# A change to a kernel

A Trainium2 kernel in Tile for eight cores. Each change is traced through the code before it is run; then its result is given, and at the end why.

## The inputs

From the reference program:

~~~python
D_MODEL = 1024
BATCH = 1
SEQ = 1024
DEPTH = 1
N_MIXERS = 3
N_POOL_LAYERS = len(range(0, DEPTH, N_MIXERS))
N_SC_LAYERS = len(range(1, DEPTH, N_MIXERS))
N_CF_LAYERS = len(range(2, DEPTH, N_MIXERS))
POOL_WINDOWS = (2, 4, 8, 16)
N_POOL_GROUPS = len(POOL_WINDOWS)
POOL_GROUP_DIM = D_MODEL // N_POOL_GROUPS
MAX_POOL = max(POOL_WINDOWS)
SHORT_CONV_WIDTH = 3
CONFORMER_KERNEL = 31
N_EXPERTS = 32
TOP_K = 4
EXPERT_DIM = D_MODEL
SWIGLU_LIMIT = 7.0
SWIGLU_ALPHA = 1.702
EXPERT_BLOCK = 128
DEEPNORM_ALPHA = (2.0 * DEPTH) ** 0.25
DEEPNORM_BETA = (8.0 * DEPTH) ** -0.25
LN_EPS = 1e-5
kernel_name = "hybrid_pool_shortconv_conformer_moe_deepnorm"
_drawn_inputs = setup_float32
def setup_float32(seed: int = 0) -> dict:
    key = jax.random.key(0)
    keys = iter(jax.random.split(key, 32))
    def nrm(shape, scale):
        return scale * jax.random.normal(next(keys), shape, jnp.float32)
    d, f = D_MODEL, EXPERT_DIM
    return {
        "x": nrm((BATCH, SEQ, d), 1.0),
        "pool_w": nrm((N_POOL_LAYERS, N_POOL_GROUPS, POOL_GROUP_DIM, POOL_GROUP_DIM),
                      DEEPNORM_BETA * POOL_GROUP_DIM ** -0.5),
        "pool_scale": 1.0 + nrm((N_POOL_LAYERS, d), 0.1),
        "sc_w_in": nrm((N_SC_LAYERS, d, 3 * d), d ** -0.5),
        "sc_conv_w": nrm((N_SC_LAYERS, SHORT_CONV_WIDTH, d), SHORT_CONV_WIDTH ** -0.5),
        "sc_w_out": nrm((N_SC_LAYERS, d, d), DEEPNORM_BETA * d ** -0.5),
        "cf_w_in": nrm((N_CF_LAYERS, d, 2 * d), d ** -0.5),
        "cf_b_in": nrm((N_CF_LAYERS, 2 * d), 0.02),
        "cf_dw_w": nrm((N_CF_LAYERS, CONFORMER_KERNEL, d), CONFORMER_KERNEL ** -0.5),
        "cf_dw_b": nrm((N_CF_LAYERS, d), 0.02),
        "cf_ln_g": 1.0 + nrm((N_CF_LAYERS, d), 0.02),
        "cf_ln_b": nrm((N_CF_LAYERS, d), 0.02),
        "cf_w_out": nrm((N_CF_LAYERS, d, d), DEEPNORM_BETA * d ** -0.5),
        "cf_b_out": nrm((N_CF_LAYERS, d), 0.02),
        "mix_ln_g": 1.0 + nrm((DEPTH, d), 0.02),
        "mix_ln_b": nrm((DEPTH, d), 0.02),
        "router_w": nrm((DEPTH, d, N_EXPERTS), d ** -0.5),
        "router_b": nrm((DEPTH, N_EXPERTS), 0.01),
        "moe_w_gu": nrm((DEPTH, N_EXPERTS, d, 2 * f), d ** -0.5),
        "moe_b_gu": nrm((DEPTH, N_EXPERTS, 2 * f), 0.02),
        "moe_w_dn": nrm((DEPTH, N_EXPERTS, f, d), DEEPNORM_BETA * f ** -0.5),
        "moe_b_dn": nrm((DEPTH, N_EXPERTS, d), 0.02),
        "ffn_ln_g": 1.0 + nrm((DEPTH, d), 0.02),
        "ffn_ln_b": nrm((DEPTH, d), 0.02),
    }
def setup_float32(seed=0):
    import zlib
    import numpy as np
    out = dict(_drawn_inputs(seed))
    spreads = {}
    factors = {'router_b': 3.529,
     'moe_b_gu': 8.0,
     'moe_b_dn': 6.427,
     'ffn_ln_g': 2.813,
     'ffn_ln_b': 2.909}
    for name, (base, spread) in spreads.items():
        noise = np.random.default_rng([zlib.crc32(name.encode()), seed]).standard_normal(out[name].shape)
        drawn = base * np.exp(spread * noise) if base else spread * noise
        out[name] = jnp.asarray(drawn.astype(out[name].dtype))
    for name, factor in factors.items():
        out[name] = (out[name] * factor).astype(out[name].dtype)
    return out
def setup_inputs():
    return {k: jnp.asarray(v).astype(jnp.bfloat16) for k, v in setup_float32(0).items()}
~~~

## The kernel

This version passes the check below.

~~~python
import numpy as np
import ml_dtypes
import concourse.bass as bass
from concourse import mybir
from concourse.libnrt import PhysicalAddress
from concourse.replica_groups import get_dma_mask_from_physical, logical_to_physical_core_id
BF = mybir.dt.bfloat16
F32 = mybir.dt.float32
I32 = mybir.dt.int32
U32 = mybir.dt.uint32
A = mybir.AluOpType
ACT = mybir.ActivationFunctionType
AX = mybir.AxisListType
ALPHA = 2.0 ** 0.25
EPS = 1e-5 / (ALPHA * ALPHA)
W = 256
EARLY_PIECES = 6
WARM0 = 8
WARM = 5
GROUPS = [list(range(8))]
CUTS = (0, 4, 8)
def input_shard_spec():
    ax = ("core_a", "core_b", "hbm")
    return {
        "moe_w_gu": (None, ax, None, None),
        "moe_b_gu": (None, ax, None),
        "moe_w_dn": (None, ax, None, None),
    }
def _band_tables():
    own = np.zeros((8, 128, 4, 128), np.float32)
    halo = np.zeros((8, 16, 4, 128), np.float32)
    s = np.arange(128)[:, None]
    q = np.arange(128)[None, :]
    for r in range(8):
        for g, w in enumerate((2, 4, 8, 16)):
            cnt = np.minimum(r * 128 + q + 1, w).astype(np.float32)
            own[r, :, g] = ((q - s >= 0) & (q - s < w)) / cnt - (q == s)
            if r:
                d = q + 16 - np.arange(16)[:, None]
                halo[r, :, g] = ((d >= 0) & (d < w)) / cnt
    return (own.reshape(8, 128, 512).astype(ml_dtypes.bfloat16),
            halo.reshape(8, 16, 512).astype(ml_dtypes.bfloat16))
def _consts():
    i = np.arange(128)
    c = np.zeros((128, 320), np.float32)
    c[:, :128] = np.eye(128)
    c[:, 128:256] = i[:, None] < i[None, :]
    c[:, 256:288] = np.arange(32)[None]
    c[:, 288:320] = np.arange(1, 33)[None]
    return c.astype(ml_dtypes.bfloat16)
def kernel(tc, ins, outs):
    nc = tc.nc
    out = outs[0]
    V, S, P, T, Y = nc.vector, nc.scalar, nc.gpsimd, nc.tensor, nc.sync
    x = ins["x"][0]
    band_own, band_halo = _band_tables()
    band = nc.inline_tensor(band_own, name="band")
    bandh = nc.inline_tensor(band_halo, name="bandh")
    cst = nc.inline_tensor(_consts(), name="cst")
    selt = nc.inline_tensor(np.repeat(np.eye(3), 128, axis=1).astype(ml_dtypes.bfloat16), name="selt")
    pid = Y.partition_id()
    with (
        tc.sbuf_pool(name="per", bufs=1) as per,
        tc.sbuf_pool(name="wts", bufs=17) as wts,
        tc.sbuf_pool(name="act", bufs=2) as act,
        tc.psum_pool(name="ps", bufs=2) as ps,
    ):
        early_cm = tc.sbuf_pool(name="early", bufs=1)
        early = early_cm.__enter__()
        gub = [ps.tile([128, 2, W], F32, name=f"gub{i}", bufs=1) for i in range(2)]
        turn = [0]
        def bank(tag, shape, dt=F32):
            if tag == "gu":
                turn[0] ^= 1
                v = gub[turn[0]][:].rearrange("p a b -> p (a b)")[:, 0:int(np.prod(shape[1:]))]
                if len(shape) == 3:
                    v = v.rearrange("p (a b) -> p a b", a=shape[1])
                elif len(shape) == 4:
                    v = v.rearrange("p (a b c) -> p a b c", a=shape[1], b=shape[2])
                return v
            return ps.tile(shape, dt, name=tag + "_t", tag=tag)
        xall = [per.tile([128, 8, 512], BF, name=f"xall{h}") for h in range(2)]
        posl = per.tile([128, 8, 4], BF, name="posl")
        recv = [per.tile([128, 8, 32, 8], BF, name=f"recv{e}") for e in range(3)]
        parts = list(zip(CUTS, CUTS[1:]))
        recv3 = [per.tile([128, 8, 32, b - a], BF, name=f"recv3_{a}") for a, b in parts]
        xo = early.tile([128, 1024], BF, name="xo")
        halo = early.tile([16, 1024], BF, name="halo")
        bt = early.tile([128, 4, 128], BF, name="bt")
        bth = early.tile([16, 4, 128], BF, name="bth")
        con = per.tile([128, 320], BF, name="con")
        wp = early.tile([128, 4, 2, 256], BF, name="wp")
        wr = early.tile([128, 8, 32], BF, name="wr")
        scb = early.tile([128, 4, 256], BF, name="scb")
        rmg = early.tile([1, 1024], BF, name="rmg")
        rmb = early.tile([1, 1024], BF, name="rmb")
        rb1 = early.tile([1, 32], BF, name="rb1")
        rows2 = per.tile([33, 1024], BF, name="rows2")
        bdn = per.tile([32, 1024], BF, name="bdn")
        bgu = per.tile([32, 256], BF, name="bgu")
        S.dma_start(out=scb[:].rearrange("p g e -> p (g e)"), in_=ins["pool_scale"][0:1, :].to_broadcast([128, 1024]))
        S.dma_start(out=rmg[:], in_=ins["mix_ln_g"][0:1, :])
        S.dma_start(out=rmb[:], in_=ins["mix_ln_b"][0:1, :])
        S.dma_start(out=con[:], in_=cst[:, :])
        Y.dma_start(out=xo[:], in_=x[bass.ds(pid * 128, 128), :])
        Y.dma_start(out=bt[:], in_=band[bass.ds(pid, 1)].rearrange("o p (g t) -> (o p) g t", g=4))
        hoff = ((pid + 7) % 8) * 128 + 112
        Y.dma_start(out=halo[:], in_=x[bass.ds(hoff, 16), :])
        Y.dma_start(out=bth[:], in_=bandh[bass.ds(pid, 1)].rearrange("o p (g t) -> (o p) g t", g=4))
        for h in range(2):
            Y.dma_start(out=wp[:, 2 * h:2 * h + 2], in_=ins["pool_w"][0, 2 * h:2 * h + 2].rearrange("g (k p) e -> p g k e", p=128))
        P.dma_start(out=rb1[:], in_=ins["router_b"][0:1, :])
        P.dma_start(out=wr[:], in_=ins["router_w"][0].rearrange("(k p) e -> p k e", p=128))
        P.dma_start(out=bgu[:], in_=ins["moe_b_gu"][0].rearrange("e (f c) -> (e f) c", c=256))
        P.dma_start(out=bdn[:], in_=ins["moe_b_dn"][0])
        P.dma_start(out=rows2[0:1, :], in_=ins["ffn_ln_g"][0:1, :])
        P.dma_start(out=rows2[32:33, :], in_=ins["ffn_ln_b"][0:1, :])
        wgu = [[None] * 8 for _ in range(4)]
        wdn = [[None] * 4 for _ in range(4)]
        todo = [(e, n, q) for e in range(4) for n in (0, 1) for q in range(8 if n == 0 else 4)]
        def stream(k, after=None):
            for _ in range(min(k, len(todo))):
                e, n, q = todo.pop(0)
                src = ins[("moe_w_gu", "moe_w_dn")[n]][0, e].rearrange("(k p) f -> p k f", p=128)
                w = wts.tile([128, 4, 512], BF, name="wch", tag="w")
                i = Y.dma_start(out=w[:], in_=src[:, q % 2 * 4:q % 2 * 4 + 4, q // 2 * 512:(q // 2 + 1) * 512])
                if after is not None:
                    tc.add_manual_dep(i.ins, after.ins.name,
                                      mybir.DependencyInfo(mybir.DependencyClass.Sync, mybir.DependencyReason.DATA),
                                      reason="the exchange takes the DMA engines first")
                    after = None
                (wgu, wdn)[n][e][q] = w
        stream(EARLY_PIECES)
        ident = con[:, 0:128]
        tri = con[:, 128:256]
        iota0 = con[:, 256:288]
        iota1 = con[:, 288:320]
        mg = early.tile([128, 1024], BF, name="mg")
        mb = early.tile([128, 1024], BF, name="mb")
        fg = per.tile([128, 1024], BF, name="fg")
        fb = per.tile([128, 1024], BF, name="fb")
        hid = [[per.tile([128, 8, W], BF, name=f"hid{i}{j}") for j in range(3)] for i in range(2)]
        yb = [ps.tile([128, 2, W], F32, name=f"yb{i}", bufs=1) for i in range(2)]
        epst = per.tile([128, 1], F32, name="epst")
        dum = per.tile([128, 1], F32, name="dum")
        ones1 = per.tile([128, 128], BF, name="ones1")
        zer = per.tile([128, 36], BF, name="zer")
        def behind(instr, first):
            tc.add_manual_dep(instr.ins, first.ins.name,
                              mybir.DependencyInfo(mybir.DependencyClass.Sync, mybir.DependencyReason.DATA),
                              reason="later work must not hold up the exchange")
        def preload(f, after):
            S.activation(dum[:], after, f, bias=epst[:, 0:1], scale=0.0)
        def bcast(row, dst, tag):
            for h in range(2):
                bp = bank(tag, [128, 512])
                T.matmul(bp[:], lhsT=ones1[0:1, :], rhs=row[:, h * 512:(h + 1) * 512], start=True, stop=True)
                S.copy(dst[:, h * 512:(h + 1) * 512], bp[:])
        order = tc.manual_schedule(engines={mybir.EngineType.PE, mybir.EngineType.Activation, mybir.EngineType.DVE})
        order.__enter__()
        wz = early.tile([128, 512], BF, name="wz")
        def busy(n, src=None):
            wb = bank("gu", [128, 512])
            for _ in range(n):
                T.matmul(wb[:], lhsT=wz[:, 0:128], rhs=wz[:], start=True, stop=True)
        V.memset(wz[:], 0)
        V.memset(ones1[:], 1.0)
        V.memset(epst[:], EPS)
        V.memset(zer[:], 0.0)
        for i in range(2):
            V.memset(yb[i][:], 0)
        preload(ACT.Sqrt, epst[:])
        busy(1)
        busy(WARM0)
        cps = bank("gu", [128, 2, 8])
        for j, r in enumerate((rmg, rmb)):
            for k in range(8):
                T.matmul(cps[:, j, k:k + 1], lhsT=r[:, k * 128:(k + 1) * 128], rhs=ones1[0:1, 0:1], start=True, stop=True)
        dT = early.tile([128, 8, 128], BF, name="dT")
        dps = [yb[h][:].rearrange("p a (b c) -> p (a b) c", b=2) for h in range(2)]
        for i in range(8):
            T.matmul(dps[i // 4][:, i % 4, :], lhsT=xo[:, i * 128:(i + 1) * 128], rhs=bt[:, i // 2, :],
                     start=i % 4 == 0, stop=False, skip_group_check=True)
        for i in range(8):
            T.matmul(dps[i // 4][:, i % 4, :], lhsT=halo[:, i * 128:(i + 1) * 128], rhs=bth[:, i // 2, :],
                     start=False, stop=i % 4 == 3, skip_group_check=True)
        gbc = early.tile([128, 2, 8], F32, name="gbc")
        gbb = early.tile([128, 2, 8], BF, name="gbb")
        wps = early.tile([128, 4, 2, 256], BF, name="wps")
        def scaled(h):
            gs = slice(2 * h, 2 * h + 2)
            V.tensor_tensor(wps[:, gs], wp[:, gs], scb[:, gs].unsqueeze(2).to_broadcast([128, 2, 2, 256]), A.mult)
        for h in range(2):
            S.activation(dT[:, 4 * h:4 * h + 4, :], dps[h], ACT.Identity, scale=1.0 / ALPHA)
        V.tensor_copy(gbc[:], cps[:])
        V.tensor_copy(gbb[:], gbc[:])
        scaled(0)
        scaled(1)
        busy(1)
        bcast(rmg, mg, "disp")
        gw = early.tile([128, 8, 32], F32, name="gw")
        wc = early.tile([128, 8, 32], F32, name="wc")
        wch = early.tile([128, 8, 32], BF, name="wch_hi")
        wcl = early.tile([128, 8, 32], BF, name="wch_lo")
        biasr = per.tile([128, 32], F32, name="biasr")
        P.tensor_tensor(gw[:], wr[:], gbc[:, 0, :].unsqueeze(2).to_broadcast([128, 8, 32]), A.mult)
        gps = bank("gu", [128, 2, 32])
        for j in range(2):
            for k in range(8):
                T.matmul(gps[:, j, :], lhsT=gbb[:, j, k:k + 1].to_broadcast([128, 128]), rhs=wr[:, k, :], start=k == 0, stop=j == 0 and k == 7)
        T.matmul(gps[:, 1, :], lhsT=ones1[0:1, :], rhs=rb1[:], start=False, stop=True)
        V.scalar_tensor_tensor(wc[:], gps[:, 0, :].unsqueeze(1).to_broadcast([128, 8, 32]), -1.0 / 1024, gw[:], A.mult, A.add)
        V.tensor_copy(biasr[:], gps[:, 1, :])
        P.tensor_copy(wch[:], wc[:])
        P.tensor_tensor(wcl[:], wc[:], wch[:], A.subtract)
        zhi = early.tile([128, 8, 128], BF, name="zhi")
        zlo = early.tile([128, 8, 128], BF, name="zlo")
        ast = per.tile([128, 2, 6], F32, name="ast")
        amv = per.tile([128, 2], F32, name="amv")
        rstd = per.tile([128, 1], F32, name="arstd")
        nmr = per.tile([128, 1], F32, name="anmr")
        zps = []
        for h in range(2):
            zt = bank("disp", [128, 4, 128])
            for j in range(4):
                i = 4 * h + j
                T.matmul(zt[:, j, :], lhsT=xo[:, i * 128:(i + 1) * 128], rhs=ident, start=j == 0, stop=False, skip_group_check=True)
            z = bank("acc", [128, 512])
            T.matmul(z[:], lhsT=ident, rhs=xo[:, h * 512:(h + 1) * 512], start=True, stop=False, skip_group_check=True)
            for gg in range(2):
                g = 2 * h + gg
                for k in range(2):
                    T.matmul(z[:, gg * 256:(gg + 1) * 256], lhsT=dT[:, 2 * g + k, :], rhs=wps[:, g, k, :],
                             start=False, stop=gg == 1 and k == 1, skip_group_check=True)
            for j in range(4):
                i = 4 * h + j
                g, eo = i // 2, (i % 2) * 128
                for k in range(2):
                    T.matmul(zt[:, j, :], lhsT=wps[:, g, k, eo:eo + 128], rhs=dT[:, 2 * g + k, :], start=False,
                             stop=j == 3 and k == 1, skip_group_check=True)
            V.bn_stats(ast[:, h, :], z[:])
            zps.append(z)
            hs = slice(4 * h, 4 * h + 4)
            S.copy(zhi[:, hs, :], zt[:])
            if h:
                V.bn_aggr(amv[:], ast[:])
            V.tensor_tensor(zlo[:, hs, :], zt[:], zhi[:, hs, :], A.subtract)
        for h in range(2):
            bp = yb[h][:].rearrange("p a b -> p (a b)")
            T.matmul(bp, lhsT=ones1[0:1, :], rhs=rmb[:, h * 512:(h + 1) * 512], start=True, stop=True)
            S.copy(mb[:, h * 512:(h + 1) * 512], bp)
            if h == 0:
                S.activation(rstd[:], amv[:, 1:2], ACT.Sqrt, bias=epst[:, 0:1])
        V.reciprocal(rstd[:], rstd[:])
        V.scalar_tensor_tensor(nmr[:], amv[:, 0:1], -1.0, rstd[:], A.mult, A.mult)
        lps = bank("disp", [128, 32])
        for i in range(8):
            for n, (l, r) in enumerate(((zhi, wch), (zhi, wcl), (zlo, wch))):
                T.matmul(lps[:], lhsT=l[:, i, :], rhs=r[:, i, :], start=i == 0 and n == 0, stop=i == 7 and n == 2)
        xh = [early.tile([128, 512], BF, name=f"xh{h}") for h in range(2)]
        xm = [per.tile([128, 512], BF, name=f"xm{h}") for h in range(2)]
        for h in range(2):
            S.activation(xh[h][:], zps[h][:], ACT.Identity, bias=nmr[:, 0:1], scale=rstd[:, 0:1])
        lg = per.tile([128, 32], F32, name="lg")
        m8 = per.tile([128, 8], F32, name="m8")
        i8 = per.tile([128, 8], U32, name="i8")
        idf = per.tile([128, 4], F32, name="idf")
        eq = per.tile([128, 4, 32], BF, name="eq")
        mask = per.tile([128, 32], BF, name="mask")
        pos1 = per.tile([128, 32], BF, name="pos1")
        V.scalar_tensor_tensor(lg[:], lps[:], rstd[:, 0:1], biasr[:], A.mult, A.add)
        V.max(m8[:], lg[:])
        V.max_index(i8[:], m8[:], lg[:])
        V.tensor_tensor(xh[0][:], xh[0][:], mg[:, 0:512], A.mult)
        V.tensor_copy(idf[:], i8[:, 0:4])
        V.tensor_tensor(eq[:], iota0.unsqueeze(1).to_broadcast([128, 4, 32]), idf[:].unsqueeze(2).to_broadcast([128, 4, 32]), A.is_equal)
        V.tensor_tensor(xm[0][:], xh[0][:], mb[:, 0:512], A.add)
        V.tensor_tensor(xh[1][:], xh[1][:], mg[:, 512:1024], A.mult)
        with nc.allow_low_precision("0/1 sums"):
            V.tensor_reduce(mask[:], eq[:].rearrange("p k e -> p e k"), AX.X, A.add)
        pps = bank("gu", [128, 32])
        T.matmul(pps[:], lhsT=tri, rhs=mask[:], start=True, stop=True)
        xready = V.tensor_tensor(xm[1][:], xh[1][:], mb[:, 512:1024], A.add)
        V.scalar_tensor_tensor(pos1[:], pps[:], 1.0, mask[:], A.add, A.mult)
        def ln_stats(banks, pre):
            mv = per.tile([128, 2], F32, name=pre + "mv")
            rstd = per.tile([128, 1], F32, name=pre + "rstd")
            nmr = per.tile([128, 1], F32, name=pre + "nmr")
            st = per.tile([128, 2, 6], F32, name=pre + "st")
            for h in range(2):
                V.bn_stats(st[:, h, :], banks[h][:])
            V.bn_aggr(mv[:], st[:])
            S.activation(rstd[:], mv[:, 1:2], ACT.Sqrt, bias=epst[:, 0:1])
            V.reciprocal(rstd[:], rstd[:])
            V.scalar_tensor_tensor(nmr[:], mv[:, 0:1], -1.0, rstd[:], A.mult, A.mult)
            return rstd, nmr
        with tc.collective(replica_groups=GROUPS, shared_outs=[posl[:], xall[0][:], xall[1][:]], sems=6) as cc:
            n = cc.remote_dma_broadcast_einops(posl[:], pos1[:], remote_sem=cc.sems[0], local_sem=cc.sems[3], rearrange="R p (S e) -> S p R e")
            n0 = cc.remote_dma_broadcast_einops(xall[0][:], xm[0][:], remote_sem=cc.sems[1], local_sem=cc.sems[4], repeat="R p f -> S p R f")
            n1 = cc.remote_dma_broadcast_einops(xall[1][:], xm[1][:], remote_sem=cc.sems[2], local_sem=cc.sems[5], repeat="R p f -> S p R f")
            cc.wait_inc(cc.sems[0], n, acquire=[posl[:]])
            cc.wait_inc(cc.sems[1], n0, acquire=[xall[0][:]])
            cc.wait_inc(cc.sems[2], n1, acquire=[xall[1][:]])
            cc.wait_inc(cc.sems[3], n, acquire_for_writing=[pos1[:]])
            cc.wait_inc(cc.sems[4], n0, acquire_for_writing=[xm[0][:]])
            cc.wait_inc(cc.sems[5], n1, acquire_for_writing=[xm[1][:]])
        stream(len(todo), xready)
        for i in range(2):
            for j in range(1, 3):
                behind(P.memset(hid[i][j][:], 0), xready)
        nm = per.tile([128, 1], F32, name="nm")
        ex = per.tile([128, 4], F32, name="ex")
        sm = per.tile([128, 1], F32, name="sm")
        gq = early.tile([128, 4, 32], F32, name="gq")
        gate = per.tile([128, 32], F32, name="gate")
        gateb = per.tile([128, 32], BF, name="gateb")
        selT = per.tile([128, 4, 2, 128], BF, name="selT")
        rsel = per.tile([128, 4, 8, 32], BF, name="rsel")
        pe = pos1[:].rearrange("p (s e) -> p e s", e=4).unsqueeze(3).to_broadcast([128, 4, 8, 32])
        ge = gateb[:].rearrange("p (s e) -> p e s", e=4).unsqueeze(3).to_broadcast([128, 4, 8, 32])
        io = iota1.unsqueeze(1).unsqueeze(1).to_broadcast([128, 4, 8, 32])
        V.tensor_scalar(nm[:], m8[:, 0:1], -1.0, None, A.mult)
        S.activation(ex[:], m8[:, 0:4], ACT.Exp, bias=nm[:, 0:1], accum_out=sm[:])
        V.tensor_tensor(rsel[:], pe, io, A.is_equal)
        rowps = []
        for i in range(2):
            for h in range(2):
                bp = yb[h][:].rearrange("p a b -> p (a b)") if i else bank("disp", [128, 512])[:]
                T.matmul(bp, lhsT=ones1[32 * i:32 * i + 1, :], rhs=rows2[32 * i:32 * i + 1, h * 512:(h + 1) * 512], start=True, stop=True)
                rowps.append(bp)
        mk = per.tile([128, 8, 4], BF, name="mk")
        V.tensor_scalar(mk[:], posl[:], 0.0, None, A.is_gt)
        V.scalar_tensor_tensor(mk[:], posl[:], 32.0, mk[:], A.is_le, A.mult)
        V.reciprocal(sm[:], sm[:])
        V.tensor_scalar(ex[:], ex[:], sm[:, 0:1], 1.0 / ALPHA, A.mult, A.mult)
        preload(ACT.Silu, sm[:])
        for k in range(4):
            S.copy((fg, fb)[k // 2][:, (k % 2) * 512:(k % 2 + 1) * 512], rowps[k])
        ops = bank("gu", [128, 9, 4])
        T.matmul(ops[:], lhsT=ones1[:], rhs=zer[:].rearrange("p (a b) -> p a b", b=4), start=True, stop=False, skip_group_check=True)
        for c in range(8):
            T.matmul(ops[:, c + 1:9, :], lhsT=ones1[:], rhs=mk[:, c:c + 1, :].to_broadcast([128, 8 - c, 4]),
                     start=False, stop=c == 7, skip_group_check=True)
        offi = per.tile([1, 4, 9], I32, name="offi")
        V.tensor_tensor(gq[:], eq[:], ex[:].unsqueeze(2).to_broadcast([128, 4, 32]), A.mult)
        V.tensor_copy(offi[:], ops[0:1].rearrange("o c e -> o e c"))
        V.tensor_scalar(offi[:, :, 8:9], offi[:, :, 8:9], 1.0, None, A.max)
        V.tensor_reduce(gate[:], gq[:].rearrange("p k e -> p e k"), AX.X, A.add)
        both = (mybir.EngineType.DVE, mybir.EngineType.Activation)
        trio = both + (mybir.EngineType.PE,)
        sdisp = per.tile([128, 4, 8, 32], BF, name="sdisp")
        def make_disp(e):
            V.tensor_tensor(sdisp[:, e], posl[:, :, e:e + 1].to_broadcast([128, 8, 32]),
                            iota1.unsqueeze(1).to_broadcast([128, 8, 32]), A.is_equal)
        make_disp(0)
        V.tensor_copy(gateb[:], gate[:])
        V.tensor_tensor(rsel[:], rsel[:], ge, A.mult)
        bps = bank("gu", [128, 2, 32])
        for u in range(2):
            T.matmul(bps[:, u, :], lhsT=bgu[:].rearrange("a (c u) -> a u c", u=2)[:, u, :], rhs=ident[:32, :32], start=True, stop=True)
        bg = per.tile([128, 32], F32, name="bg")
        bu1 = per.tile([128, 32], F32, name="bu1")
        V.tensor_copy(bg[:], bps[:, 0, :])
        V.tensor_scalar(bu1[:], bps[:, 1, :], 1.0, 1.0 / 1.702, A.add, A.mult)
        gt = bank("disp", [32, 128], BF)
        T.transpose(gt[:], gateb[:], ident)
        gts = per.tile([32, 128], BF, name="gts")
        S.copy(gts[:], gt[:])
        acc = [bank("acc", [128, 512]) for _ in range(2)]
        for h in range(2):
            T.matmul(acc[h][:], lhsT=ident, rhs=xm[h][:], start=True, stop=False)
        early_cm.__exit__(None, None, None)
        late_cm = tc.sbuf_pool(name="late", bufs=1, reuse_waits="tile")
        late = late_cm.__enter__()
        zall = [late.tile([128, 8, 512], BF, name=f"zall{h}") for h in range(2)]
        def gather_rows(e):
            out = []
            for h in range(2):
                tp = bank("disp", [128, 8, 128], BF)
                for d in range(8):
                    T.transpose(tp[:, d, :], recv[e][:, 4 * h:4 * h + 4, :, d].rearrange("p s j -> p (s j)"), ident)
                ys = act.tile([128, 8, 128], BF, name="ys")
                (S.copy if h else V.tensor_copy)(ys[:], tp[:])
                out.append(ys)
            return out
        def add_rows(e, rows_):
            for h in range(2):
                for q in range(2):
                    T.matmul(acc[q][:], lhsT=selT[:, e, h, :], rhs=rows_[h][:, 4 * q:4 * q + 4, :].rearrange("p a b -> p (a b)"),
                             start=False, stop=e == 3 and h == 1)
        def load_offsets(e):
            _, offs = nc.values_load_multi_w_load_instructions(
                offi[0:1, e, 0:8], engines=both, min_val=0, max_val=W - 32,
                skip_runtime_bounds_check_because="a sum of at most 7 cell counts, each at most 32")
            _, (n,) = nc.values_load_multi_w_load_instructions(
                offi[0:1, e, 8:9], engines=trio, min_val=1, max_val=W,
                skip_runtime_bounds_check_because="a sum of 8 cell counts, each at most 32, and at least 1")
            one = [(1, n), (1, 1), (1, 1), (1, 1)]
            four = [(1, n), (W, 2), (1, 1), (1, 1)]
            i = 2 * (e % 2)
            regs = {}
            T.move_shape([T.shape_register(i)], [one])
            for eng in (V, S):
                eng.move_shape([eng.shape_register(i), eng.shape_register(i + 1)], [one, four])
            for eng in (T, V, S):
                regs[eng] = (eng.shape_register(i), eng.shape_register(i + 1))
            return offs, regs
        def dispatch(e, half, q, tag="disp"):
            dp = bank(tag, [128, 4, 4, 32])
            for cc in range(4):
                for d in range(4):
                    T.matmul(dp[:, cc, d, :], lhsT=xall[q][:, 4 * half + cc, d * 128:(d + 1) * 128],
                             rhs=sdisp[:, e, 4 * half + cc, :], start=True, stop=True)
            return dp
        def place(dps, offs, xa, half, ccs, qs=(0, 1)):
            for cc in ccs:
                for q in qs:
                    (S.copy if q else V.tensor_copy)(xa[q][:, :, bass.ds(offs[4 * half + cc], 32)], dps[q][:, cc])
        def new_xa():
            return [act.tile([128, 4, W], BF, name=f"xa{q}") for q in range(2)]
        def gather_part(i):
            a, b = parts[i]
            out = []
            for h in range(2):
                tp = bank("disp", [128, b - a, 128], BF)
                for d in range(b - a):
                    T.transpose(tp[:, d, :], recv3[i][:, 4 * h:4 * h + 4, :, d].rearrange("p s j -> p (s j)"), ident)
                ys = late.tile([128, b - a, 128], BF, name=f"ys3_{i}{h}")
                (S.copy if h else V.tensor_copy)(ys[:], tp[:])
                out.append(ys)
            return out
        def add_part(i, rows_):
            a, b = parts[i]
            for h in range(2):
                for q in range(2):
                    lo, hi = max(a, 4 * q), min(b, 4 * q + 4)
                    if lo < hi:
                        T.matmul(acc[q][:, (lo - 4 * q) * 128:(hi - 4 * q) * 128], lhsT=selT[:, 3, h, :],
                                 rhs=rows_[h][:, lo - a:hi - a, :].rearrange("p a b -> p (a b)"), start=False,
                                 stop=h == 1 and hi == 4 * q + 4)
        ycc = tc.collective(replica_groups=GROUPS, shared_outs=[r[:] for r in recv + recv3 + zall], sems=5 + len(parts))
        cc = ycc.__enter__()
        def to_owners(i, dst, src):
            n = cc.remote_dma_broadcast_einops(dst[:], src[:], remote_sem=cc.sems[i], rearrange="R p S j d -> S p R j d")
            cc.wait_inc(cc.sems[i], n, acquire=[dst[:]])
        offs, regs = load_offsets(0)
        xa = new_xa()
        got = [dispatch(0, half, 0, "gu") for half in range(2)]
        for half in range(2):
            place([got[half]] * 2, offs, xa, half, range(4), (0,))
        tp = bank("disp", [128, 8, 128], BF)
        for e in range(4):
            for h in range(2):
                T.transpose(tp[:, 2 * e + h, :], rsel[:, e, 4 * h:4 * h + 4, :].rearrange("p s j -> p (s j)"), ident)
        S.copy(selT[:].rearrange("p e h t -> p (e h) t"), tp[:])
        for h in range(2):
            T.matmul(acc[h][:], lhsT=gts[:], rhs=bdn[:, h * 512:(h + 1) * 512], start=False, stop=False)
        busy(WARM)
        got = [dispatch(0, half, 1) for half in range(2)]
        for half in range(2):
            place([got[half]] * 2, offs, xa, half, range(4), (1,))
        for e in range(1, 4):
            make_disp(e)
        for e in range(4):
            cur = offs
            p1, v1, v4, s1, s4 = regs[T][0], *regs[V], *regs[S]
            gm, um, sg = hid[e % 2]
            def gate_up(f, gp, ks):
                wv = [wgu[e][f // 2 * 2 + h][:, :, f % 2 * 256:f % 2 * 256 + 256].rearrange("p k (f u) -> p k u f", u=2) for h in range(2)]
                for u in range(2):
                    for k in ks:
                        T.matmul(gp[:, u, :].shape_from_register(p1), lhsT=wv[k // 4][:, k % 4, u, :],
                                 rhs=xa[k // 4][:, k % 4, 0:W].shape_from_register(p1), start=u == 0 and k == 0,
                                 stop=u == 1 and k == 7, skip_group_check=True)
            ahead = []
            if e == 0:
                ahead = [bank("gu", [128, 2, W]), bank("gu", [128, 2, W]), yb[0], yb[1]]
                for f in range(4):
                    gate_up(f, ahead[f], range(4))
            for f in range(8):
                if f < len(ahead):
                    gp = ahead[f]
                    gate_up(f, gp, range(4, 8))
                else:
                    gp = bank("gu", [128, 2, W])
                    gate_up(f, gp, range(8))
                col = e * 8 + f
                V.tensor_scalar(gm[:, f, :].shape_from_register(v1), gp[:, 0, :].shape_from_register(v1), bg[:, col:col + 1], 7.0, A.add, A.min)
                S.activation(um[:, f, :].shape_from_register(s1), gp[:, 1, :].shape_from_register(s1), ACT.Identity,
                             bias=bu1[:, col:col + 1], scale=1.0 / 1.702)
                if f % 2:
                    q = slice(f - 1, f + 1)
                    S.activation(sg[:, q].shape_from_register(s4), gm[:, q].shape_from_register(s4), ACT.Silu, scale=1.702)
                    V.tensor_scalar(um[:, q].shape_from_register(v4), um[:, q].shape_from_register(v4), -6.0 / 1.702, 8.0 / 1.702, A.max, A.min)
                    V.tensor_tensor(gm[:, q], sg[:, q], um[:, q], A.mult)
                if e >= 2 and f == 0:
                    got = gather_rows(e - 2)
                if e >= 2 and f == 2:
                    add_rows(e - 2, got)
                if e < 3 and f == 1:
                    offs, regs = load_offsets(e + 1)
                    nxa = new_xa()
                if e < 3 and f in (2, 4):
                    dps_ = [dispatch(e + 1, f // 4, q) for q in range(2)]
                if e < 3 and 2 <= f <= 5:
                    place(dps_, offs, nxa, f // 4, (0, 1) if f % 2 == 0 else (2, 3))
            if e < 3:
                xa = nxa
            else:
                preload(ACT.Sqrt, sg[:, 7, 0:1])
            if e < 3:
                yS = act.tile([128, 8, 32, 8], BF, name="yS")
            else:
                y3 = [late.tile([128, 8, 32, b - a], BF, name=f"y3_{a}") for a, b in parts]
            def project(d2, fs, stop):
                for dd in range(2):
                    for f in fs:
                        T.matmul(yp[d2][:, dd, :].shape_from_register(p1), lhsT=wdn[e][d2 // 2 * 2 + f // 4][:, f % 4, (d2 % 2 * 2 + dd) * 128:(d2 % 2 * 2 + dd + 1) * 128],
                                 rhs=gm[:, f, :].shape_from_register(p1), start=dd == 0 and f == 0,
                                 stop=stop and dd == 1 and f == 7, skip_group_check=True)
            def spread(d2):
                for c in range(8):
                    src = yp[d2][:, :, bass.ds(cur[c], 32)]
                    if e < 3:
                        dst = yS[:, c, :, 2 * d2:2 * d2 + 2]
                    else:
                        i = [i for i, (a, b) in enumerate(parts) if a <= 2 * d2 < b][0]
                        dst = y3[i][:, c, :, 2 * d2 - parts[i][0]:2 * d2 - parts[i][0] + 2]
                    (S.copy if d2 % 2 else V.tensor_copy)(dst.rearrange("p j d -> p d j"), src)
                if e == 3 and 2 * d2 + 2 == parts[i][1]:
                    to_owners(3 + i, recv3[i], y3[i])
            yp = [yb[0][:], yb[1][:], bank("gu", [128, 2, W]), yb[0][:]]
            for d2 in range(2):
                project(d2, range(6), False)
            for d2 in range(2):
                project(d2, (6, 7), True)
                spread(d2)
            for d2 in range(2, 4):
                project(d2, range(4), False)
            for d2 in range(2, 4):
                project(d2, range(4, 8), True)
                spread(d2)
            if e < 3:
                to_owners(e, recv[e], yS)
        add_rows(2, gather_rows(2))
        for i in range(len(parts)):
            add_part(i, gather_part(i))
        order.__exit__(None, None, None)
        rs2, nm2 = ln_stats(acc, "b")
        zo = [late.tile([128, 512], BF, name=f"zo{h}") for h in range(2)]
        for h in range(2):
            sl = slice(h * 512, (h + 1) * 512)
            S.activation(zo[h][:], acc[h][:], ACT.Identity, bias=nm2[:, 0:1], scale=rs2[:, 0:1])
            V.tensor_tensor(zo[h][:], zo[h][:], fg[:, sl], A.mult)
            V.tensor_tensor(zo[h][:], zo[h][:], fb[:, sl], A.add)
        last = 3 + len(parts)
        for arm in tc.SwitchCoreId([mybir.EngineType.Pool], n=128):
            rank = arm.logical % 8
            first = arm.logical - rank
            to = PhysicalAddress.from_phys(logical_to_physical_core_id(first, arm.node_id_4), node_id=arm.node_id_4)
            def engines(r):
                return get_dma_mask_from_physical(logical_to_physical_core_id(first + r, arm.node_id_4), to.phys)
            for h in range(2):
                cc.remote_dma(zall[h][:, rank, :], zo[h][:], remote_sem=cc.sems[last + h], pid=to.pnc,
                              routing_id=to.rid, dma_engine_mask=engines(rank))
            if rank == 0:
                total = sum(engines(r).bit_count() for r in range(8))
                for h in range(2):
                    cc.wait_inc(cc.sems[last + h], total, acquire=[zall[h][:]])
        with tc.If(pid == 0):
            for h in range(2):
                Y.dma_start(out=out[0][:, h * 512:(h + 1) * 512].rearrange("(r p) f -> p r f", p=128), in_=zall[h][:])
        ycc.__exit__(None, None, None)
        late_cm.__exit__(None, None, None)
~~~

## The check

Each version is built for the chip and then run in the instruction-level simulator with its race detector on. The run must end, and the outputs must be finite and agree with the reference within bounds. A version can fail by a data race, a semaphore race, a deadlock, NaN or inf, wrong values, a read of memory that it has not written, or a refusal by the build. The simulator fills memory that was never written with NaN and refuses most reads of bytes that still belong to an earlier tile. Tile gives a tile its slot at its first write; tiles of one tag take their slots in the order in which the code first writes them, while other ready work may be reordered; a deadlock over slots is found when the kernel is built.

## Change 1, to the kernel above

~~~diff
--- before.py
+++ after.py
@@ -282,18 +282,6 @@
         T.matmul(pps[:], lhsT=tri, rhs=mask[:], start=True, stop=True)
         xready = V.tensor_tensor(xm[1][:], xh[1][:], mb[:, 512:1024], A.add)
         V.scalar_tensor_tensor(pos1[:], pps[:], 1.0, mask[:], A.add, A.mult)
-        def ln_stats(banks, pre):
-            mv = per.tile([128, 2], F32, name=pre + "mv")
-            rstd = per.tile([128, 1], F32, name=pre + "rstd")
-            nmr = per.tile([128, 1], F32, name=pre + "nmr")
-            st = per.tile([128, 2, 6], F32, name=pre + "st")
-            for h in range(2):
-                V.bn_stats(st[:, h, :], banks[h][:])
-            V.bn_aggr(mv[:], st[:])
-            S.activation(rstd[:], mv[:, 1:2], ACT.Sqrt, bias=epst[:, 0:1])
-            V.reciprocal(rstd[:], rstd[:])
-            V.scalar_tensor_tensor(nmr[:], mv[:, 0:1], -1.0, rstd[:], A.mult, A.mult)
-            return rstd, nmr
         with tc.collective(replica_groups=GROUPS, shared_outs=[posl[:], xall[0][:], xall[1][:]], sems=6) as cc:
             n = cc.remote_dma_broadcast_einops(posl[:], pos1[:], remote_sem=cc.sems[0], local_sem=cc.sems[3], rearrange="R p (S e) -> S p R e")
             n0 = cc.remote_dma_broadcast_einops(xall[0][:], xm[0][:], remote_sem=cc.sems[1], local_sem=cc.sems[4], repeat="R p f -> S p R f")
@@ -372,7 +360,7 @@
         early_cm.__exit__(None, None, None)
         late_cm = tc.sbuf_pool(name="late", bufs=1, reuse_waits="tile")
         late = late_cm.__enter__()
-        zall = [late.tile([128, 8, 512], BF, name=f"zall{h}") for h in range(2)]
+        zall = [late.tile([128, 1024], BF, name=f"zall{r}") for r in range(8)]
         def gather_rows(e):
             out = []
             for h in range(2):
@@ -438,11 +426,16 @@
                         T.matmul(acc[q][:, (lo - 4 * q) * 128:(hi - 4 * q) * 128], lhsT=selT[:, 3, h, :],
                                  rhs=rows_[h][:, lo - a:hi - a, :].rearrange("p a b -> p (a b)"), start=False,
                                  stop=h == 1 and hi == 4 * q + 4)
-        ycc = tc.collective(replica_groups=GROUPS, shared_outs=[r[:] for r in recv + recv3 + zall], sems=5 + len(parts))
+        ycc = tc.collective(replica_groups=GROUPS, shared_outs=[r[:] for r in recv + recv3 + zall], sems=11 + len(parts))
         cc = ycc.__enter__()
         def to_owners(i, dst, src):
             n = cc.remote_dma_broadcast_einops(dst[:], src[:], remote_sem=cc.sems[i], rearrange="R p S j d -> S p R j d")
             cc.wait_inc(cc.sems[i], n, acquire=[dst[:]])
+            return cc.last_trigger
+        ring = [yb[0], yb[1], gub[0], gub[1]]
+        def next_bank():
+            ring.append(ring.pop(0))
+            return ring[-1][:]
         offs, regs = load_offsets(0)
         xa = new_xa()
         got = [dispatch(0, half, 0, "gu") for half in range(2)]
@@ -472,9 +465,14 @@
                         T.matmul(gp[:, u, :].shape_from_register(p1), lhsT=wv[k // 4][:, k % 4, u, :],
                                  rhs=xa[k // 4][:, k % 4, 0:W].shape_from_register(p1), start=u == 0 and k == 0,
                                  stop=u == 1 and k == 7, skip_group_check=True)
+            def multiply(q, v):
+                u = um[:, q] if q.stop - q.start == 2 else um[:, q.start, :]
+                V.tensor_scalar(u.shape_from_register(v), u.shape_from_register(v), -6.0 / 1.702, 8.0 / 1.702, A.max, A.min)
+                V.tensor_tensor(gm[:, q], sg[:, q], um[:, q], A.mult)
+            owed = None
             ahead = []
             if e == 0:
-                ahead = [bank("gu", [128, 2, W]), bank("gu", [128, 2, W]), yb[0], yb[1]]
+                ahead = [next_bank() for _ in range(4)]
                 for f in range(4):
                     gate_up(f, ahead[f], range(4))
             for f in range(8):
@@ -482,17 +480,15 @@
                     gp = ahead[f]
                     gate_up(f, gp, range(4, 8))
                 else:
-                    gp = bank("gu", [128, 2, W])
+                    gp = next_bank()
                     gate_up(f, gp, range(8))
                 col = e * 8 + f
-                V.tensor_scalar(gm[:, f, :].shape_from_register(v1), gp[:, 0, :].shape_from_register(v1), bg[:, col:col + 1], 7.0, A.add, A.min)
+                gate = V.tensor_scalar(gm[:, f, :].shape_from_register(v1), gp[:, 0, :].shape_from_register(v1), bg[:, col:col + 1], 7.0, A.add, A.min)
                 S.activation(um[:, f, :].shape_from_register(s1), gp[:, 1, :].shape_from_register(s1), ACT.Identity,
                              bias=bu1[:, col:col + 1], scale=1.0 / 1.702)
-                if f % 2:
-                    q = slice(f - 1, f + 1)
-                    S.activation(sg[:, q].shape_from_register(s4), gm[:, q].shape_from_register(s4), ACT.Silu, scale=1.702)
-                    V.tensor_scalar(um[:, q].shape_from_register(v4), um[:, q].shape_from_register(v4), -6.0 / 1.702, 8.0 / 1.702, A.max, A.min)
-                    V.tensor_tensor(gm[:, q], sg[:, q], um[:, q], A.mult)
+                if owed is not None:
+                    multiply(*owed)
+                    owed = None
                 if e >= 2 and f == 0:
                     got = gather_rows(e - 2)
                 if e >= 2 and f == 2:
@@ -500,10 +496,20 @@
                 if e < 3 and f == 1:
                     offs, regs = load_offsets(e + 1)
                     nxa = new_xa()
+                if e == 3 and f == 4:
+                    behind(to_owners(2, recv[2], yS), gate)
                 if e < 3 and f in (2, 4):
                     dps_ = [dispatch(e + 1, f // 4, q) for q in range(2)]
                 if e < 3 and 2 <= f <= 5:
                     place(dps_, offs, nxa, f // 4, (0, 1) if f % 2 == 0 else (2, 3))
+                if f in (1, 3, 5):
+                    q = slice(f - 1, f + 1)
+                    S.activation(sg[:, q].shape_from_register(s4), gm[:, q].shape_from_register(s4), ACT.Silu, scale=1.702)
+                    owed = q, v4
+                elif f > 5:
+                    S.activation(sg[:, f, :].shape_from_register(s1), gm[:, f, :].shape_from_register(s1), ACT.Silu, scale=1.702)
+                    owed = slice(f, f + 1), v1
+            multiply(*owed)
             if e < 3:
                 xa = nxa
             else:
@@ -529,30 +535,42 @@
                     (S.copy if d2 % 2 else V.tensor_copy)(dst.rearrange("p j d -> p d j"), src)
                 if e == 3 and 2 * d2 + 2 == parts[i][1]:
                     to_owners(3 + i, recv3[i], y3[i])
-            yp = [yb[0][:], yb[1][:], bank("gu", [128, 2, W]), yb[0][:]]
+            yp = [next_bank() for _ in range(4)]
             for d2 in range(2):
-                project(d2, range(6), False)
+                project(d2, range(7), False)
             for d2 in range(2):
-                project(d2, (6, 7), True)
+                project(d2, (7,), True)
                 spread(d2)
             for d2 in range(2, 4):
                 project(d2, range(4), False)
             for d2 in range(2, 4):
                 project(d2, range(4, 8), True)
                 spread(d2)
-            if e < 3:
+            if e < 2:
                 to_owners(e, recv[e], yS)
         add_rows(2, gather_rows(2))
-        for i in range(len(parts)):
-            add_part(i, gather_part(i))
+        busy(4)
+        add_part(0, gather_part(0))
+        busy(4)
+        add_part(1, gather_part(1))
+        fst = late.tile([128, 2, 6], F32, name="fst")
+        fmv = late.tile([128, 2], F32, name="fmv")
+        frs = late.tile([128, 1], F32, name="frs")
+        fnm = late.tile([128, 1], F32, name="fnm")
+        zu = late.tile([128, 512], BF, name="zu")
+        zo = [late.tile([128, 512], BF, name=f"zo{h}") for h in range(2)]
+        for h in range(2):
+            V.bn_stats(fst[:, h, :], acc[h][:])
+        V.bn_aggr(fmv[:], fst[:])
+        S.activation(frs[:], fmv[:, 1:2], ACT.Sqrt, bias=epst[:, 0:1])
+        V.scalar_tensor_tensor(zu[:], acc[1][:], fmv[:, 0:1], fg[:, 512:1024], A.subtract, A.mult)
+        V.reciprocal(frs[:], frs[:])
+        V.scalar_tensor_tensor(fnm[:], fmv[:, 0:1], -1.0, frs[:], A.mult, A.mult)
+        S.activation(zo[0][:], acc[0][:], ACT.Identity, bias=fnm[:, 0:1], scale=frs[:, 0:1])
+        V.scalar_tensor_tensor(zo[1][:], zu[:], frs[:, 0:1], fb[:, 512:1024], A.mult, A.add)
+        V.tensor_tensor(zo[0][:], zo[0][:], fg[:, 0:512], A.mult)
+        V.tensor_tensor(zo[0][:], zo[0][:], fb[:, 0:512], A.add)
         order.__exit__(None, None, None)
-        rs2, nm2 = ln_stats(acc, "b")
-        zo = [late.tile([128, 512], BF, name=f"zo{h}") for h in range(2)]
-        for h in range(2):
-            sl = slice(h * 512, (h + 1) * 512)
-            S.activation(zo[h][:], acc[h][:], ACT.Identity, bias=nm2[:, 0:1], scale=rs2[:, 0:1])
-            V.tensor_tensor(zo[h][:], zo[h][:], fg[:, sl], A.mult)
-            V.tensor_tensor(zo[h][:], zo[h][:], fb[:, sl], A.add)
         last = 3 + len(parts)
         for arm in tc.SwitchCoreId([mybir.EngineType.Pool], n=128):
             rank = arm.logical % 8
@@ -560,15 +578,14 @@
             to = PhysicalAddress.from_phys(logical_to_physical_core_id(first, arm.node_id_4), node_id=arm.node_id_4)
             def engines(r):
                 return get_dma_mask_from_physical(logical_to_physical_core_id(first + r, arm.node_id_4), to.phys)
-            for h in range(2):
-                cc.remote_dma(zall[h][:, rank, :], zo[h][:], remote_sem=cc.sems[last + h], pid=to.pnc,
+            for h in (1, 0):
+                cc.remote_dma(zall[rank][:, h * 512:(h + 1) * 512], zo[h][:], remote_sem=cc.sems[last + rank], pid=to.pnc,
                               routing_id=to.rid, dma_engine_mask=engines(rank))
             if rank == 0:
-                total = sum(engines(r).bit_count() for r in range(8))
-                for h in range(2):
-                    cc.wait_inc(cc.sems[last + h], total, acquire=[zall[h][:]])
+                for r in range(8):
+                    cc.wait_inc(cc.sems[last + r], 2 * engines(r).bit_count(), acquire=[zall[r][:]])
         with tc.If(pid == 0):
-            for h in range(2):
-                Y.dma_start(out=out[0][:, h * 512:(h + 1) * 512].rearrange("(r p) f -> p r f", p=128), in_=zall[h][:])
+            for r in range(8):
+                Y.dma_start(out=out[0][r * 128:(r + 1) * 128, :], in_=zall[r][:])
         ycc.__exit__(None, None, None)
         late_cm.__exit__(None, None, None)
~~~

### Trace

1. The diff, hunk by hunk.
- `ln_stats` and its `per` tiles go.
- `zall` changes from two [128, 8, 512] tiles to eight [128, 1024] tiles in `late`.
- `sems` becomes 11 + 2 = 13; `to_owners` returns `cc.last_trigger`; `next_bank` rotates `yb[0], yb[1], gub[0], gub[1]`.
- `multiply`/`owed` delays the product; SiLU for f = 6, 7 is taken singly.
- `to_owners(2, ...)` moves into e = 3, f = 4, behind `gate`.
- `yp` takes four ring banks; the first projection covers `range(7)`.
- `busy(4)` is added before each part gather.
- The final layer norm is written out with `fst, fmv, frs, fnm, zu, zo` in `late`.
- Remote rows go to `zall[rank]`, one semaphore per rank, with eight stores to `out`.

2. Semaphores. `last` = 3 + 2 = 5, so ranks use 5..12 of 13, while `to_owners` uses 0..4. Each sender issues h = 1 and h = 0 to one semaphore; rank 0 waits for `2 * engines(r).bit_count()`, the full sum of both transfers. The Trainium skill's DMA page warns that a partial count says nothing about which bytes landed; here only the total is waited on. Closed.

3. Bank ring. Expert 0 takes four banks ahead, four for f = 4..7 and four for `yp`: 12, a multiple of 4. The other experts take 8 + 4. Thus f = 0, 4 use `yb[0]`, f = 3, 7 use `gub[1]`, and `yp` is `yb0, yb1, gub0, gub1`. Each has shape [128, 2, 256] fp32, 2 KiB, one bank. Reuse of `yb[0]` by `project(0)` follows the readers of f = 4 by tile tracking.
Could `spread` read unwritten columns beyond n? `yb` had a memset; `busy(1)` and `busy(WARM0)` toggled `turn`, so both `gub` tiles were filled over 512 columns. Old values are finite and the zero columns of `selT` discard them. Closed.

4. The delayed product. At f = 1, `owed = (0:2, v4)`, run at f = 2; at f = 5, `owed = (4:6, v4)`, run at f = 6; at f = 6 `owed = (6:7, v1)`, run at f = 7; the last runs after the loop. All eight slices are multiplied once. `project(..., range(7))` needs slices 0..6, and slice 6 comes after the f = 7 gate, whose matmuls precede the projection on PE. `load_offsets(e + 1)` sets registers 2 * ((e + 1) % 2), so the captured `v4` of e is untouched. The product spans all W columns, but `sg` and `um` had a memset. Closed.

5. The moved exchange. At e = 3, `yS` still names the tile of e = 2, and `spread` wrote it under that name. `recv[2]` is read only by `gather_rows(2)` after the loop. `gate` depends on no `recv[2]`, so `behind` makes no loop. The new local `gate` hides the tile `gate`, whose last use, the copy to `gateb`, is earlier. What `last_trigger` holds is not printed.

6. Final norm. For h = 1: `zu = (acc - mean) * fg`, then `zu * rstd + fb`. For h = 0 it is the earlier form. Each VectorE instruction has at most one PSUM tensor input, as the Trainium skill's PSUM page requires. Values agree.

7. The added `busy(4)`. Its matmul reads `lhsT=wz[:, 0:128], rhs=wz[:]`, and `wz = early.tile([128, 512], BF, name="wz")`. `early_cm.__exit__` runs before the `late` pool opens on that region. The last reader of `wz` was `busy(WARM)`, ahead of the expert loop; it is now the second `busy(4)`, after `add_part(0, gather_part(0))`. Do late tiles needed before that point take the bytes of `wz`?

8. A layout by declaration, in bytes per partition. Before `wz`: xo 2048, halo 2048, bt 1024, bth 1024, wp 4096, wr 512, scb 2048, rmg 2048, rmb 2048, rb1 64, mg 2048, mb 2048: 21056, so `wz` is 21056..22080. By first write, the DMA-written tiles without mg and mb give 16960..17984.
Late: `zall` 8 × 2048 = 16384; `y3` 2 × 2048 up to 20480; `ys3_0` two of 1024 up to 22528. The first placement of `wz` meets `ys3_00` and `ys3_01`; the second meets `y3[0]` at 16384..18432. Were `wz` at the base, from its dependency-free memset, it would meet `zall`.

9. What an overlap does. The pool says `reuse_waits="tile"`, and a tile's release depends on all its accessors. A late tile over `wz` waits for the second `busy(4)`. The PE order is manual: before that `busy(4)` stand the transposes of `recv3[0]`, fed by `y3[0]`, and `add_part(0)`, which reads `ys3_00` and `ys3_01`.
If `y3[0]` waits: `y3[0]` → `busy(4)` → transposes → `recv3[0]` → `y3[0]`, a cycle. If `ys3_0x` waits: `ys3_0x` → `busy(4)` → `add_part(0)` → `ys3_0x`, again a cycle. If `y3[1]` waits, VectorE and ScalarE stop ahead of the `ys3_0x` copies, with the same result. If `zall` waits, and its readiness is signalled with the other shared outputs, the exchange cannot begin.
Only an overlap with `ys3_1x`, `fst` or later tiles, or none, escapes. Were the bytes freed at pool exit instead, the read would meet another tile's data.

10. Before the change `busy(WARM)` also read `wz` after the exit, but neither it nor what stands ahead of it in the PE order needs a late tile, so its release depended on none of them. The two new calls lose that property.

11. Space: late needs 16384 + 4096 + 4096 + about 3300 bytes, below early's 38048, so the peak does not grow.

12. Weighing. Semaphores, banks, product order and norm close. The late read of `wz` does not: under the computed placements a late tile waits for a matmul that in turn waits for that tile. A slot deadlock found at the build is the expected outcome; an allocator that places late tiles elsewhere would let it pass, and a read of foreign bytes is the lesser alternative.

Verdict before the run: it deadlocks (chance of passing: 35 in 100).

### Result

The version deadlocked.

~~~text
concourse.bass_interp.DeadlockException: Deadlock detected!
Tile wch_464 (needed by I-465, InstDMACopy from kernel.py::126) is waiting for a slot of tag 'w' of pool 'wts' (bufs=17); all of that tag's slots are held by wch_430, wch_432, wch_434, wch_436, wch_438, wch_440, wch_442, wch_444, wch_446, wch_448, wch_450, wch_452, wch_454, wch_456, wch_458, wch_460, wch_462.
If the tiles on a line above must be live at the same time, raise bufs= for their tag or give some of them another tag.
Core 0, ins I-467, InstDMACopy from kernel.py::126 deadlocked waiting for instruction I-465, InstDMACopy from kernel.py::126 to start in instruction I-467
Core 0, ins I-469, InstDMACopy from kernel.py::126 deadlocked waiting for instruction I-467, InstDMACopy from kernel.py::126 to start in instruction I-469
Core 0, ins I-541, BassTilePoolBoundary (release boundary of pool early) from kernel.py::360 deadlocked waiting for instruction I-2194, InstMatmult from kernel.py::165 to complete in instruction I-541
Core 0, ins I-541, BassTilePoolBoundary (release boundary of pool early) from kernel.py::360 deadlocked waiting for instruction I-2211, InstMatmult from kernel.py::165 to complete in instruction I-541
Core 0, ins I-541, BassTilePoolBoundary (release boundary of pool e
~~~

## Trying a fix

Steps 7 and 9 found it. Line 360 is `early_cm.__exit__`: boundary I-541 awaits I-2194 and I-2211, line 165's matmuls, likely the two `busy(4)` calls. The waiting `wch_464` is likely a consequence. The message is cut. `wz` must outlive `early`, so it belongs in `per`.

~~~diff
--- before.py
+++ after.py
@@ -159,5 +159,5 @@
         order = tc.manual_schedule(engines={mybir.EngineType.PE, mybir.EngineType.Activation, mybir.EngineType.DVE})
         order.__enter__()
-        wz = early.tile([128, 512], BF, name="wz")
+        wz = per.tile([128, 512], BF, name="wz")
         def busy(n, src=None):
             wb = bank("gu", [128, 512])
~~~

Only `wz` among the early tiles is used after the pool's exit, so its move leaves the boundary without a later matmul to await. The 1024 bytes go from `early` to `per`; `late` stays smaller than `early`, so the peak should not grow. Both `busy(4)` calls remain. What remains open is a second fault hidden by the deadlock, in the delayed exchange behind `gate` or the shared per-rank semaphores; both look sound, so a pass is likely. Chance of passing: 83 in 100.

The patched version passed the check.

The run confirms that moving `wz` to `per` cures the fault for the check, with both `busy(4)` calls and the rest of the change kept; the patched version was not run on a chip. It adds no order and gives up no overlap; the 1024 bytes of `wz` merely stay allocated to the end. Which matmuls I-2194 and I-2211 are, and why `wch_464` waited, were guesses marked likely, which the run does not settle singly.

## Why change 1 failed

A pool's release boundary waits for every accessor of the pool's tiles, wherever in program order it stands. The matmuls in `busy` read `wz`, so a call placed near the end of the manually ordered PE stream holds back the release of `early` until the PE arrives there. The PE arrives only after transposes that need the exchange, and the exchange uses tiles of the pool that follows, `zall` and `y3`. The ring likely closes there.

Before the change the last reader, `busy(WARM)`, stood before the expert loop and needed no late tile.

On a chip. The build stops while the instructions are being ordered, so no program exists and nothing reaches a chip.

The trace in hindsight. Step 7 found the late read of `wz` after the pool's exit; step 9 turned it into a slot deadlock, and step 10 rightly told it from `busy(WARM)`.

Step 9 claims too much where it says "Only an overlap with `ys3_1x`, `fst` or later tiles, or none, escapes": the message shows a release boundary of the pool `early` waiting for matmuls, and its printed part does not name the late tiles that wait in turn, so whether address overlap with `wz` decided stays open. The byte layouts of step 8 rest on a guess about placement that the message does not confirm. Step 3 is wrong in a detail: a cell slot that no token fills gives a zero row (partition) of `selT`, not a zero column.

The pass of the patched version settles the other places for the check: the thirteen semaphores, the bank ring, the delayed product, the moved exchange whose `last_trigger` is not printed, and the written-out norm, all unchanged there.

To carry over. When a change adds a call to a helper that reads a tile captured earlier, check that the tile's pool is still open there; a read placed after the pool's exit, and dependent on tiles of the pool that follows, can hold that pool's release boundary in a cycle.
